# A change to a kernel

A Trainium2 kernel in Tile for eight cores. Each change is traced through the code before it is run; then its result is given, and at the end why.

## The inputs

From the reference program:

~~~python
D_MODEL = 1024
BATCH = 1
SEQ = 256
DEPTH = 1
DEC_BATCH = 1
DEC_SEQ = 1024
PAST_LEN = 128
GLA_HEADS = 4
GLA_DK = 64
GLA_DV = 128
GLA_QK_WIDTH = GLA_HEADS * GLA_DK
GLA_WIDTH = GLA_HEADS * GLA_DV
GLA_GATE_RANK = 16
GLA_GATE_TAU = 16.0
GLA_CHUNK = 64
RWKV_HEAD = 64
RWKV_WIDTH = D_MODEL - GLA_WIDTH
RWKV_HEADS = RWKV_WIDTH // RWKV_HEAD
RWKV_DECAY_RANK = 64
RWKV_AAA_RANK = 64
RWKV_GATE_RANK = 128
RWKV_GN_EPS = 64e-5
MIX_WIDTH = GLA_WIDTH + RWKV_WIDTH
GLA_SPLITS = (GLA_QK_WIDTH, GLA_QK_WIDTH, GLA_WIDTH, GLA_WIDTH, GLA_GATE_RANK, GLA_GATE_RANK)
RWKV_SPLITS = (RWKV_WIDTH, RWKV_WIDTH, RWKV_WIDTH, RWKV_DECAY_RANK, RWKV_DECAY_RANK, RWKV_AAA_RANK, RWKV_GATE_RANK)
GLA_COLS = sum(GLA_SPLITS)
RWKV_COLS = sum(RWKV_SPLITS)
IN_COLS = GLA_COLS + RWKV_COLS
D_FF = 2816
MEM_TOKENS = 256
MEM_HEADS = 4
MEM_HEAD_DIM = D_MODEL // MEM_HEADS
LN_EPS = 1e-5
DEEPNORM_ALPHA = (2.0 * DEPTH) ** 0.25
DEEPNORM_BETA = (8.0 * DEPTH) ** -0.25
~~~

## The kernel

This version passes the check below. Parts that the changes do not touch are left out, as marked.

~~~python
import math
import numpy as np
import ml_dtypes
from concourse import mybir
import concourse.bass as bass
from concourse.replica_groups import get_cc_xor_peer_info
ACT = mybir.ActivationFunctionType
ALU = mybir.AluOpType
BF = mybir.dt.bfloat16
F32 = mybir.dt.float32
HF = mybir.dt.float16
U16 = mybir.dt.uint16
P = 128
GROUPS = [list(range(8))]
ALPHA = 2.0 ** 0.25
NT = 164
NFF = 22
DECAY_SCALE = -math.exp(-0.5)
DUMP = None
def dump(name, ap):
    if DUMP is not None:
        DUMP(name, ap)
def input_shard_spec():
    return {}
def _consts():
    cols, parts, off = {}, [], 0
    def add(name, a):
        nonlocal off
        full = np.zeros((P, a.shape[1]), np.float32)
        full[: a.shape[0]] = a
        cols[name] = (off, a.shape[1])
        parts.append(full)
        off += a.shape[1]
# ... lines 34 to 63 left out
def kernel(tc, ins, outs):
    nc = tc.nc
    V, S, T, G = nc.vector, nc.scalar, nc.tensor, nc.gpsimd
# ... lines 67 to 77 left out
    with es:
# ... lines 79 to 81 left out
        def ps(shape, dt=F32, tag="ps", bufs=8):
            return psp.tile(shape, dt, name="ps_" + tag, tag=tag, bufs=bufs)
        def sb(shape, dt, name, tag=None, bufs=1):
            return pool.tile(shape, dt, name=name, tag=tag or name, bufs=bufs)
        def wtile(shape, name):
            return wpool.tile(shape, BF, name=name, tag="w", bufs=5)
        def mm(out, lhsT, rhs, start=True, stop=True, **kw):
            T.matmul(out, lhsT, rhs, start=start, stop=stop, **kw)
        def table(name):
            tc.keep_in_program_order(S.preload_act_table_set(name))
        zrhs = sb([P, 512], BF, "zrhs")
        V.memset(zrhs[:], 0.0)
        def warm(n, rhs=None):
            pw = ps([P, 512])
            for _ in range(n):
                tc.keep_in_program_order(T.matmul(pw[:], zrhs[:, 0:P] if rhs is None else rhs, zrhs[:], start=True, stop=True))
        X, XP = ins["x_sample"][0], ins["x_prompt"][0]
# ... lines 99 to 112 left out
        def C(name):
            o, n = ccols[name]
            return ct[:, o : o + n]
        edge = sb([P, 2], F32, "edge")
        nc.scalar.dma_start(out=edge[:], in_=mdram[bass.ds(pida, 1), :, :].rearrange("o p c -> (o p) c"))
        def ffn_in_load(w, c):
            wt = wtile([P, 8, 2, 256], "win")
            for h in range(2):
                nc.sync.dma_start(
                    out=wt[:, :, h, :],
                    in_=w[:, h * 2816 + c * 256 : h * 2816 + (c + 1) * 256].rearrange("(k p) f -> p k f", p=P),
                )
            return wt
# ... lines 126 to 133 left out
        row = [0, 0]
        def vec(which, name, n=None):
            t = (va, vb)[which]
            ap = ins[name][tuple(slice(None) for _ in ins[name].shape)].flatten()
            n = n or ap.shape[0]
            k = n // P
            r0 = row[which]
            (S, G)[which].dma_start(out=t[r0 : r0 + k, :], in_=ap[0 : k * P].rearrange("(r c) -> r c", c=P))
            pcol[name] = (which, r0)
            row[which] += k
# ... lines 144 to 157 left out
        pvb = sb([P, P], F32, "pvb")
        def pv(name, k=0, n=1, rows=slice(0, P)):
            which, r0 = pcol[name]
            return (pva, pvb)[which][rows, r0 + k : r0 + k + n]
# ... lines 162 to 176 left out
        def ffn(w_in, w_out, xin, n, zout):
# ... lines 178 to 189 left out
            for c in range(4):
# ... lines 191 to 201 left out
                zout(c, po)
        def layer_norm(z, n, g, b, out, eps, pre=None, fill=None):
            sq = sb([P, 8, NT], BF, "lnsq")
            s1 = ps([P, n])
# ... lines 206 to 249 left out
        def mem_load():
            nc.sync.dma_start(out=ct[:, P : 7 * P], in_=cdram[:, P : 7 * P])
            for s4 in range(4):
                src = (ins["mem_prompt"], ins["mem_sample"])[s4 // 2][0]
                nc.sync.dma_start(out=memt[s4][:], in_=src[(s4 % 2) * P : (s4 % 2 + 1) * P, :])
            for hh in range(2):
                nc.sync.dma_start(
                    out=wkv[:, :, hh * P : (hh + 1) * P],
                    in_=ins["ca_w_kv"][0][:, bass.ds(hh * 1024 + pid * P, P)].rearrange("(k p) f -> p k f", p=P),
                )
        def params():
            for t, o in ((va, pva), (vb, pvb)):
                pt = ps([P, P], BF)
                T.transpose(pt[:], t[:], ident)
                V.tensor_copy(o[:], pt[:])
        def mu_diag():
            mp0, mn0 = pcol["rwkv_mu_prev"][1], pcol["rwkv_mu_next"][1]
            cmu = sb([P, 15], F32, "cmu")
            V.tensor_tensor(cmu[:], pvb[:, mp0 : mp0 + 15], pvb[:, mn0 : mn0 + 15], ALU.add)
            V.tensor_scalar(cmu[:], cmu[:], -1.0, 1.0, ALU.mult, ALU.add)
            for j, (t, o) in enumerate(((pvb, mp0), (cmu, 0), (pvb, mn0))):
                dg = mud[j]
                for i in range(15):
                    if j == 1:
                        S.mul(dg[:, i, :], identH[:], t[:, o + i : o + i + 1])
                    else:
                        G.tensor_scalar(dg[:, i, :], identH[:], t[:, o + i : o + i + 1], None, ALU.mult)
        mag = sb([P, 4, 2], F32, "memag")
        def mem_stats(s4):
            st = sb([P, 2, 6], F32, "memst", bufs=2)
            for hh in range(2):
                V.bn_stats(st[:, hh, :], memt[s4][:, hh * 512 : (hh + 1) * 512])
            V.bn_aggr(mag[:, s4, :], st[:])
        def mem_rstd():
            V.tensor_scalar(mag[:, :, 1], mag[:, :, 1], 1e-5, None, ALU.add)
            S.activation(mag[:, :, 1], mag[:, :, 1], ACT.Ln)
            S.activation(mag[:, :, 1], mag[:, :, 1], ACT.Exp, scale=-0.5)
        def mem_trans(s4):
            mn = sb([P, 1024], HF, "memn", tag=("WU", "bk")[s4 % 2])
            V.tensor_scalar(mn[:], memt[s4][:], mag[:, s4, 0:1], mag[:, s4, 1:2], ALU.subtract, ALU.mult)
            pt = ps([P, 8, P], HF)
            for k in range(8):
                T.transpose(pt[:, k, :], mn[:, k * P : (k + 1) * P], identH[:])
            for k in range(8):
                o = mT[:, k, s4 * P : (s4 + 1) * P]
                if k % 2:
                    S.activation(o, pt[:, k, :], ACT.Identity, scale=pv("mem_ln_g", k), bias=pv("mem_ln_b", k))
                else:
                    V.tensor_scalar(o, pt[:, k, :], pv("mem_ln_g", k), pv("mem_ln_b", k), ALU.mult, ALU.add)
        def mem_k():
            pk = ps([P, 512])
            for k in range(8):
                tc.keep_in_program_order(T.matmul(pk[:], wkv[:, k, 0:P], mT[:, k, :], start=k == 0, stop=k == 7))
            S.copy(kvmine[:, 0:512], pk[:])
        def mem_v():
            pk = ps([P, 4, P])
            for t4 in range(4):
                for k in range(8):
                    tc.keep_in_program_order(T.matmul(pk[:, t4, :], mT[:, k, t4 * P : (t4 + 1) * P], wkv[:, k, P : 2 * P], start=k == 0, stop=k == 7))
            return lambda: S.copy(kvmine[:, 512:1024], pk[:].rearrange("p a b -> p (a b)"))
# ... lines 310 to 312 left out
        zrecv = sb([P, 8, NT], HF, "zrecv", tag="kt")
# ... lines 314 to 356 left out
        with tc.collective(replica_groups=GROUPS, shared_outs=[zrecv[:]], sems=4, alternate_barrier_sems=True) as cc:
# ... lines 358 to 363 left out
            for c in range(4):
                cc.wait_inc(cc.sems[c], 16, acquire=[zrecv[:, 2 * c : 2 * c + 2, :]])
        x1T = sb([P, 8, NT], HF, "x1T")
        evacs = []
        def fill():
            evacs.append(mem_v())
        def add_partner(c):
            cs = slice(2 * c, 2 * c + 2)
            V.scalar_tensor_tensor(z1[:, cs, :], zrecv[:, cs, :], 0.5 / ALPHA, z1[:, cs, :], ALU.mult, ALU.add)
# ... lines 373 to 377 left out
        evacs[0]()
        def broadcast(dst, src, sems_name, **kw):
            with tc.collective(replica_groups=GROUPS, shared_outs=[dst], sems=1) as cc:
                (recv,) = cc.sems
                inc = cc.remote_dma_broadcast_einops(dst, src, remote_sem=recv, **kw)
                cc.wait_inc(recv, inc, acquire=[dst])
        mw = ins["mix_w_in"][0]
        def wload(src, c0, n, hold=None):
            wt = wtile([P, 8, 512], "wmix")
            if hold is not None:
                V.tensor_copy(wt[0:1, 0, 0:1], hold)
            nc.sync.dma_start(out=wt[:, :, 0:n], in_=src[:, c0 : c0 + n].rearrange("(k p) f -> p k f", p=P))
            return wt
        wup = sb([P, 2, 512], BF, "wup")
        G.memset(wup[:], 0.0)
        G.dma_start(out=wup[0:64, 0, :], in_=ins["rwkv_w_up_fwd"][0])
        G.dma_start(out=wup[64:128, 1, :], in_=ins["rwkv_w_up_bwd"][0])
        w0 = sb([P, 2, 512], BF, "w0")
        G.memset(w0[:], 0.0)
        G.dma_start(out=w0[0:1, 0, :], in_=ins["rwkv_w0_fwd"][:, :])
        G.dma_start(out=w0[0:1, 1, :], in_=ins["rwkv_w0_bwd"][:, :])
        gup = sb([32, 2, 256], BF, "gup")
        G.memset(gup[:], 0.0)
        G.dma_start(out=gup[0:16, 0, :], in_=ins["gla_gate_up_fwd"][0])
        G.dma_start(out=gup[16:32, 1, :], in_=ins["gla_gate_up_bwd"][0])
        gb0 = sb([32, 2, 256], BF, "gb0")
        G.memset(gb0[:], 0.0)
        G.dma_start(out=gb0[0:1, 0, :], in_=ins["gla_gate_b_fwd"][:, :])
        G.dma_start(out=gb0[0:1, 1, :], in_=ins["gla_gate_b_bwd"][:, :])
        aup = sb([64, 512], BF, "aup")
        G.dma_start(out=aup[:], in_=ins["rwkv_a_up"][0])
        gateup = sb([P, 512], BF, "gateup")
        G.dma_start(out=gateup[:], in_=ins["rwkv_g_up"][0])
        def proj(pp, wt, c0, m):
            for k in range(8):
                mm(pp, wt[:, k, c0 : c0 + m], x1T[:, k, :], k == 0, k == 7)
        pending = []
        def flush(keep=0):
            while len(pending) > keep:
                pending.pop(0)()
        def shift(wt, c0, idx, m, n, out, out_p, then=None):
            pp = ps([m, n, NT])
            for j in range(n):
                proj(pp[:, j, :], wt, c0 + j * P, m)
            psb = sb([P, 2, NT], HF, "sh_p", bufs=3)
            S.copy(psb[0:m, 0:n, :], pp[:])
            def rest():
                pq = ps([m, n, 162])
                for j in range(n):
                    for o in range(3):
                        mm(pq[:, j, :], mud[o][0:m, idx + j, 0:m], psb[0:m, j, o : o + 162], o == 0, o == 2)
                V.tensor_copy(out, pq[:, :, 0:128])
                V.tensor_copy(out_p, pq[:, :, 130:162])
                if then is not None:
                    then()
            flush()
            pending.append(rest)
        def shift1(wt, c0, idx, m, t, then=None):
            shift(wt, c0, idx, m, 1, t[:, 0:128].unsqueeze(1), t[:, 128:160].unsqueeze(1), then)
        table("sigmoid_and_others")
        wt = wtile([P, 8, 512], "wmix")
        nc.sync.dma_start(out=wt[:, :, 0:32], in_=mw[:, 1536:1568].rearrange("(k p) f -> p k f", p=P))
        nc.sync.dma_start(out=wt[:, :, 32:352], in_=mw[:, 3104:3424].rearrange("(k p) f -> p k f", p=P))
        wdT = sb([P, 160], HF, "wdT")
        adT = sb([64, 160], HF, "adT")
        gdT = sb([P, 160], HF, "gdT")
        ggT = sb([32, 160], HF, "ggT")
        shift1(wt, 32, 12, P, wdT, lambda: S.activation(wdT[:], wdT[:], ACT.Tanh))
        shift1(wt, 160, 13, 64, adT)
        shift1(wt, 224, 14, P, gdT, lambda: S.activation(gdT[:], gdT[:], ACT.Sigmoid))
        pp = ps([32, NT])
        proj(pp[:], wt, 0, 32)
        S.copy(ggT[:, 0:128], pp[:, 1:129])
        S.copy(ggT[:, 128:160], pp[:, 131:163])
        sgS = sb([P, 2, 512], HF, "sgS")
        sgP = sb([P, 2, 512], HF, "sgP")
        G.memset(sgP[:], 0.0)
        for d in range(2):
            pp = ps([P, 512])
            mm(pp[:], wdT[:, 0:128], wup[:, d, :], True, False)
            mm(pp[:], C("row0"), w0[:, d, :], False, True)
            S.activation(sgS[:, d, :], pp[:], ACT.Sigmoid)
            pp = ps([32, 512])
            mm(pp[:], wdT[:, 128:160], wup[:, d, :], True, False)
            mm(pp[:], C("row0")[:, 0:32], w0[:, d, :], False, True)
            S.activation(sgP[0:32, d, :], pp[:], ACT.Sigmoid)
        aT = sb([P, 4, 160], HF, "aT")
        for i in range(4):
            pp = ps([P, 160])
            mm(pp[:], aup[:, i * P : (i + 1) * P], adT[:])
            S.activation(aT[:, i, :], pp[:], ACT.Sigmoid, bias=pv("rwkv_a0", i))
        fill_q = []
        def fill(n=1):
            for _ in range(n):
                if fill_q:
                    fill_q.pop(0)()
        def plain_block(c0, name, scales, hold=None):
            o = sb([P, 4, 160], HF, name)
            wt = []
            def half_(i):
                if not wt:
                    wt.append(wload(mw, c0, 512, hold))
                pp = ps([P, 2, NT])
                for j in range(2):
                    proj(pp[:, j, :], wt[0], (i + j) * P, P)
                S.mul(o[:, i : i + 2, 0:128], pp[:, :, 1:129], scales[i // 2])
                S.mul(o[:, i : i + 2, 128:160], pp[:, :, 131:163], scales[i // 2])
            fill_q.append(lambda: half_(0))
            fill_q.append(lambda: half_(2))
            return o
        def rw_block(c0, idx0, name, hold=None):
            o = sb([P, 4, 160], HF, name)
            wt = wload(mw, 1568 + c0, 512, hold)
            for i in (0, 2):
                shift(wt, i * P, idx0 + i, P, 2, o[:, i : i + 2, 0:128], o[:, i : i + 2, 128:160])
            return o
        table("natural_log_exp_and_others")
        laS = sb([P, 2, 256], HF, "laS")
        laP = sb([P, 2, 256], HF, "laP")
        G.memset(laP[:], 0.0)
        for src_, n, out_ in ((ggT[:, 0:128], 128, laS), (ggT[:, 128:160], 32, laP)):
            pp = ps([n, 2, 256])
            for d in range(2):
                mm(pp[:, d, :], src_, gup[:, d, :], True, False)
                mm(pp[:, d, :], C("row0")[0:32, 0:n], gb0[:, d, :], False, True)
            ab = sb([P, 2, 256], F32, "la_ab", bufs=2)
            S.activation(ab[0:n], pp[:], ACT.Abs)
            S.activation(ab[0:n], ab[0:n], ACT.Exp, scale=-1.0)
            S.activation(ab[0:n], ab[0:n], ACT.Ln, bias=1.0)
            V.scalar_tensor_tensor(out_[0:n], pp[:], 0.0, ab[0:n], ALU.min, ALU.subtract)
        krT = rw_block(512, 4, "krT")
        flush()
        rT = rw_block(0, 0, "rT")
        flush()
        kkT = sb([P, 4, 160], HF, "kkT")
        kq = sb([P, 4, 160], BF, "kq")
        for i in range(4):
            V.tensor_scalar(kkT[:, i, :], krT[:, i, :], pv("rwkv_k_k", i), None, ALU.mult)
        V.tensor_tensor(kq[:], kkT[:], kkT[:], ALU.mult)
        rn = sb([P, 4, 160], F32, "rn")
        for i in range(0, 4, 2):
            pp = ps([P, 2, 160])
            mm(pp[:], C("blk64"), kq[:, i : i + 2, :])
            V.tensor_scalar(rn[:, i : i + 2, :], pp[:], 1e-24, None, ALU.max)
        rnb = sb([P, 4, 160], F32, "rnb")
        S.activation(rn[:], rn[:], ACT.Ln, scale=2.0 ** 30)
        lnb = sb([P, 1], F32, "lnb")
        V.memset(lnb[:], 15.0 * math.log(2.0))
        S.activation(rnb[:], rn[:], ACT.Exp, scale=-0.5, bias=lnb[:])
        V.tensor_tensor(kkT[:], kkT[:], rnb[:], ALU.mult)
        k2T = sb([P, 4, 160], HF, "k2T")
        for i in range(4):
            ka1 = sb([P, 1], F32, "ka1", bufs=4)
            V.tensor_scalar(ka1[:], pv("rwkv_k_a", i), -1.0, 1.0, ALU.mult, ALU.add)
            V.tensor_scalar(k2T[:, i, :], aT[:, i, :], pv("rwkv_k_a", i), ka1[:], ALU.mult, ALU.add)
        V.tensor_tensor(k2T[:], k2T[:], krT[:], ALU.mult)
        nbT = sb([P, 4, 160], HF, "nbT")
        V.tensor_scalar(nbT[:], aT[:], -1.0, None, ALU.mult)
        V.tensor_tensor(nbT[:], nbT[:], kkT[:], ALU.mult)
        kvall = sb([P, 8, 1024], HF, "kvall", tag="hT")
        broadcast(kvall[:], kvmine[:], "kv", repeat="R p f -> S p R f")
        ar = sb([P, 2, 4, 2, 160], BF, "ar")
        bt = sb([P, 2, 4, 160], BF, "bt")
        kt = sb([P, 2, 4, 160], BF, "kt")
        rho = sb([P, 2, 4, 2], BF, "rho")
        for d in range(2):
            for i in range(4):
                pp = ps([P, 322])
                for which, (sg_, tri, o, n) in enumerate(((sgS, C(f"tri{d}"), 0, 128), (sgP, C(f"trip{d}"), 128, 32))):
                    l = sg_[:, d, i * P : (i + 1) * P]
                    mm(pp[:, o : o + n], l, tri[:, 0:n])
                    mm(pp[:, 160 + o : 160 + o + n], l, tri[:, n : 2 * n])
                    mm(pp[:, 320 + which : 321 + which], l, C("half")[:, 0:1])
                E = sb([P, 322], BF, "E", bufs=2)
                E2 = sb([P, 160], BF, "E2", bufs=2)
                S.activation(E[:], pp[:], ACT.Exp, scale=DECAY_SCALE)
                S.activation(E2[:], pp[:, 0:160], ACT.Exp, scale=-DECAY_SCALE)
                V.tensor_tensor(ar[:, d, i, 1, :], rT[:, i, :], E[:, 0:160], ALU.mult)
                V.tensor_tensor(ar[:, d, i, 0, :], kkT[:, i, :], E[:, 160:320], ALU.mult)
                V.tensor_tensor(bt[:, d, i, :], nbT[:, i, :], E2[:], ALU.mult)
                V.tensor_tensor(kt[:, d, i, :], k2T[:, i, :], E2[:], ALU.mult)
                V.tensor_copy(rho[:, d, i, :], E[:, 320:322])
        vT = rw_block(1024, 8, "vT")
        flush()
        sc = sb([P, 20, 4, P], HF, "sc")
        Tm = sb([P, 20, P], HF, "Tm")
        TT = sb([P, 20, P], HF, "TT")
        G.tensor_copy(Tm[:], ident.unsqueeze(1).broadcast_to([P, 20, P]))
        G.tensor_copy(TT[:], ident.unsqueeze(1).broadcast_to([P, 20, P]))
        def lvmask(l, d, n):
            return C(f"lv{l}_{d}").bitcast(U16).unsqueeze(1).broadcast_to([P, n, P])
        def half(ap, l, par):
            return ap.rearrange("p u (b q m) -> p u b q m", q=2, m=1 << l)[:, :, :, par, :]
        def lvh(l, d, par, n):
            v = C(f"lv{l}_{d}").bitcast(U16).rearrange("p (b q m) -> p b q m", q=2, m=1 << l)[:, :, par, :]
            return v.unsqueeze(1).broadcast_to([P, n, 64 >> l, 1 << l])
        def evac_scores(u, d, pp):
            dst = sc[:, u, :, :].rearrange("p a b -> p (a b)")
            V.copy_predicated(half(TT[:, u : u + 1, :], 0, 1 - d), lvh(0, 1 - d, 1 - d, 1), half(pp[:, 0:P].unsqueeze(1), 0, 1 - d))
            if u % 2 == 0:
                V.tensor_tensor(dst, pp[:], C(f"smask{d}"), ALU.mult)
            else:
                raw = sb([P, 512], F32, "scr", tag="la_ab", bufs=2)
                S.copy(raw[:], pp[:])
                G.tensor_tensor(dst, raw[:], C(f"smask{d}"), ALU.mult)
        Bt = sb([P, 20, P], BF, "Bt")
        bk = sb([P, 2, 16, 64], BF, "bk")
        vtok = sb([P, 8, 64], HF, "vtok")
        vpu = sb([P, 2, 64], HF, "vpu")
        bkbd = sb([P, 2, 4, 4, 64], BF, "bkbd")
        G.memset(bkbd[:], 0.0)
        def tok_i(i):
            pt = ps([P, 2, 3, P], BF)
            for d in range(2):
                T.transpose(pt[:, d, 0, :], ar[:, d, i, 0, 0:128], ident)
                T.transpose(pt[:, d, 1, :], bt[:, d, i, 0:128], ident)
                T.transpose(pt[:, d, 2, :], kt[:, d, i, 0:128], ident)
            for d in range(2):
                us = slice(d * 8 + 2 * i, d * 8 + 2 * i + 2)
                S.copy(Bt[:, us, 0:64], pt[:, d, 0, :].rearrange("p (a b) -> p a b", a=2))
                S.copy(bk[:, :, us, :], pt[:, d, 1:3, :].rearrange("p q (a b) -> p q a b", a=2))
        def tok_v():
            pt = ps([P, 4, P], HF)
            for i in range(4):
                T.transpose(pt[:, i, :], vT[:, i, 0:128], identH)
            S.copy(vtok[:].rearrange("p a b -> p (a b)"), pt[:].rearrange("p a b -> p (a b)"))
        def tok_p():
            pt = ps([P, 6, P], BF)
            pth = ps([P, P], HF)
            for i in range(4):
                qs = slice(i * 32, i * 32 + 32)
                for d in range(2):
                    T.transpose(pt[qs, d * 3, :], ar[:, d, i, 0, 128:160], ident)
                    T.transpose(pt[qs, d * 3 + 1, :], bt[:, d, i, 128:160], ident)
                    T.transpose(pt[qs, d * 3 + 2, :], kt[:, d, i, 128:160], ident)
                T.transpose(pth[qs, :], vT[:, i, 128:160], identH)
            S.copy(vpu[:].rearrange("p a b -> p (a b)"), pth[:])
            for d in range(2):
                V.tensor_copy(Bt[:, 16 + 2 * d : 18 + 2 * d, 0:64], pt[:, d * 3, :].rearrange("p (a b) -> p a b", a=2))
                for i in range(4):
                    qs = slice(i * 32, i * 32 + 32)
                    V.tensor_copy(bkbd[qs, :, 2 * d : 2 * d + 2, i, :], pt[qs, d * 3 + 1 : d * 3 + 3, :].rearrange("p q (a b) -> p q a b", a=2))
        for i_ in range(4):
            fill_q.append(lambda i_=i_: tok_i(i_))
        fill_q.append(tok_v)
        fill_q.append(tok_p)
        def vunit(u):
            return vtok[:, u % 8, :] if u < 16 else vpu[:, u % 2, :]
        for d in range(2):
            for h in range(8):
                i, hp = h // 2, h % 2
                hs = slice(hp * 64, hp * 64 + 64)
                pp = ps([P, 512])
                pv4 = pp[:].rearrange("p (x y c) -> p x y c", x=2, y=2)
                mm(pv4[:, :, 0, :], bt[hs, d, i, 0:128], ar[hs, d, i, :, 0:128])
                mm(pv4[:, :, 1, :], kt[hs, d, i, 0:128], ar[hs, d, i, :, 0:128])
                evac_scores(d * 8 + h, d, pp)
                if h % 2:
                    fill()
            for hp in range(2):
                hs = slice(hp * 64, hp * 64 + 64)
                pp = ps([P, 512])
                pv4 = pp[:].rearrange("p (x y c) -> p x y c", x=2, y=2)
                mm(pp[:], C("zeros")[hs, :], C("smask0")[hs, :], True, True)
                for i in range(4):
                    qs = slice(i * 32, i * 32 + 32)
                    mm(pv4[qs, :, 0, qs], bt[hs, d, i, 128:160], ar[hs, d, i, :, 128:160], False, True, skip_group_check=True, tile_position=(hp * 64, i * 32))
                    mm(pv4[qs, :, 1, qs], kt[hs, d, i, 128:160], ar[hs, d, i, :, 128:160], False, True, skip_group_check=True, tile_position=(hp * 64, i * 32))
                evac_scores(16 + d * 2 + hp, d, pp)
        fill(9)
        def rhs_v(g0):
            n = min(8, 20 - g0)
            pp = ps([P, 8, 64])
            for u in range(g0, g0 + n):
                mm(pp[:, u - g0, :], sc[:, u, 1, :], vunit(u))
            S.copy(Bt[:, g0 : g0 + n, 64:128], pp[:, 0:n, :])
        qt = sb([P, 2, 2, 160], BF, "qt")
        ktg = sb([P, 2, 2, 160], BF, "ktg")
        rhog = sb([P, 2, 2, 2], BF, "rhog")
        qkT = plain_block(0, "qkT", (0.125, 1.0), zrecv[0:1, 7, 0:1])
        def gla_E(d, i):
            pp = ps([P, 162])
            for which, (la_, tri, o, n) in enumerate(((laS, C(f"tri{d}"), 0, 128), (laP, C(f"trip{d}"), 128, 32))):
                l = la_[:, d, i * P : (i + 1) * P]
                mm(pp[:, o : o + n], l, tri[:, 0:n])
                mm(pp[:, 160 + which : 161 + which], l, C("half")[:, 0:1])
            E = sb([P, 162], BF, "Eg", bufs=2)
            E2 = sb([P, 160], BF, "E2g", bufs=2)
            S.activation(E[:], pp[:], ACT.Exp, scale=1.0 / 16)
            S.activation(E2[:], pp[:, 0:160], ACT.Exp, scale=-1.0 / 16)
            G.tensor_tensor(qt[:, d, i, :], qkT[:, i, :], E[:, 0:160], ALU.mult)
            G.tensor_tensor(ktg[:, d, i, :], qkT[:, 2 + i, :], E2[:], ALU.mult)
            G.tensor_copy(rhog[:, d, i, :], E[:, 160:162])
        for d_ in range(2):
            for i_ in range(2):
                fill_q.append(lambda d_=d_, i_=i_: gla_E(d_, i_))
        vgT = plain_block(512, "vgT", (1.0, 1.0))
        ga = sb([P, 2, 2, 2, P], HF, "ga")
        gap_ = sb([64, 2, 2, 64], HF, "gap")
        def gla_A(hp):
            hs = slice(hp * 64, hp * 64 + 64)
            pp = ps([P, 2, 2, P])
            for d in range(2):
                for i in range(2):
                    mm(pp[:, d, i, :], ktg[hs, d, i, 0:128], qt[hs, d, i, 0:128])
            raw = sb([P, 512], F32, "scr", tag="la_ab", bufs=2)
            S.copy(raw[:], pp[:].rearrange("p a b c -> p (a b c)"))
            rv = raw[:].rearrange("p (a b c) -> p a b c", a=2, b=2)
            for d in range(2):
                G.tensor_tensor(ga[:, hp, d, :, :], rv[:, d], C(f"smask{d}")[:, 256:512].rearrange("p (a b) -> p a b", a=2), ALU.mult)
        def gla_Ap(hp):
            hs = slice(hp * 64, hp * 64 + 64)
            pp = ps([64, 2, 64])
            mm(pp[:].rearrange("p a b -> p (a b)"), C("zeros")[hs, 0:64], C("zeros")[hs, 0:128], True, True)
            for d in range(2):
                for i in range(2):
                    qs = slice(i * 32, i * 32 + 32)
                    mm(pp[qs, d, qs], ktg[hs, d, i, 128:160], qt[hs, d, i, 128:160], False, True, skip_group_check=True, tile_position=(hp * 64, i * 32))
            raw = sb([64, 2, 64], F32, "scrp", bufs=2)
            S.copy(raw[:], pp[:])
            for d in range(2):
                G.tensor_tensor(gap_[:, hp, d, :], raw[:, d, :], C(f"gpm{d}")[0:64, :], ALU.mult)
        kgt = sb([P, 2, 4, 64], BF, "kgt")
        vgt = sb([P, 4, P], HF, "vgt")
        kgb = sb([64, 2, 2, 2, 64], BF, "kgb", tag="kkT")
        vgp = sb([64, 2, P], HF, "vgp")
        G.memset(kgb[:], 0.0)
        def gla_k():
# ... lines 706 to 711 left out
            for i in range(2):
                qs = slice(i * 32, i * 32 + 32)
                for d in range(2):
                    T.transpose(pt[qs, d, :], ktg[:, d, i, 128:160], ident)
            for i in range(2):
                qs = slice(i * 32, i * 32 + 32)
                S.copy(kgb[qs, :, :, i, :], pt[qs, 0:2, :].rearrange("p d (a b) -> p d a b", a=2))
        def gla_v():
            pth = ps([P, 4, P], HF)
            for i in range(4):
                T.transpose(pth[:, i, :], vgT[:, i, 0:128], identH[:])
            S.copy(vgt[:], pth[:])
            pth = ps([64, 2, P], HF)
            for i in range(2):
                qs = slice(i * 32, i * 32 + 32)
                for hp in range(2):
                    T.transpose(pth[qs, hp, :], vgT[:, 2 * i + hp, 128:160], identH[:])
            S.copy(vgp[:], pth[:])
        for hp_ in range(2):
            fill_q.append(lambda hp_=hp_: gla_A(hp_))
            fill_q.append(lambda hp_=hp_: gla_Ap(hp_))
        fill_q.append(gla_k)
        fill_q.append(gla_v)
        for g_ in range(0, 20, 8):
            fill_q.append(lambda g_=g_: rhs_v(g_))
        gateT = sb([P, 4, 160], HF, "gateT")
        bon = sb([P, 4, 160], HF, "bon")
        bonv = sb([P, 4, 160], HF, "bonv")
        G.tensor_tensor(kq[:], rT[:], k2T[:], ALU.mult)
        for i in range(4):
            G.tensor_scalar(bon[:, i, :], kq[:, i, :], pv("rwkv_r_k", i), None, ALU.mult)
        def bonus(i):
            pp = ps([P, 2, 160])
            mm(pp[:], C("blk64"), bon[:, i : i + 2, :])
            S.copy(bonv[:, i : i + 2, :], pp[:])
            G.tensor_tensor(bonv[:, i : i + 2, :], bonv[:, i : i + 2, :], vT[:, i : i + 2, :], ALU.mult)
        def gate_i(i):
            pp = ps([P, 2, 160])
            for j in range(2):
                mm(pp[:, j, :], gateup[:, (i + j) * P : (i + j + 1) * P], gdT[:])
            S.copy(gateT[:, i : i + 2, :], pp[:])
        for i_ in (0, 2):
            fill_q.append(lambda i_=i_: bonus(i_))
            fill_q.append(lambda i_=i_: gate_i(i_))
        ggn = plain_block(1024, "ggn", (1.0, 1.0))
        Xb = sb([P, 20, P], HF, "Xb")
        G.memset(Xb[:], 0.0)
        tgroups = [[(0, 8, 0)], [(8, 8, 1)], [(16, 2, 0), (18, 2, 1)]]
        for l in range(7):
            act = [g_ for g_ in tgroups if not (g_[0][0] >= 16 and l >= 5)]
            def tview(t):
                return t[:].rearrange("p u (b m) -> p u b m", m=1 << l)
            for parts in act:
                nn = sum(p_[1] for p_ in parts)
                u00 = parts[0][0]
                px = ps([P, nn, 64])
                for u0, n, d in parts:
                    for u in range(u0, u0 + n):
                        mm(px[:, u - u00, :], sc[:, u, 0, :], half(Tm[:, u : u + 1, :], l, d)[:, 0])
                for u0, n, d in parts:
                    if l == 0:
                        V.copy_predicated(half(Tm[:, u0 : u0 + n, :], l, d), lvh(l, d, d, n), tview(px)[:, u0 - u00 : u0 - u00 + n])
                    else:
                        S.copy(half(Xb[:, u0 : u0 + n, :], l, d), tview(px)[:, u0 - u00 : u0 - u00 + n])
                if l:
                    fill()
            if l == 0:
                continue
            for parts in act:
                last = l == 6 or (parts[0][0] >= 16 and l == 4)
                nn = sum(p_[1] for p_ in parts)
                u00 = parts[0][0]
                if not last:
                    pa = ps([P, nn, 64])
                    for u0, n, d in parts:
                        for u in range(u0, u0 + n):
                            mm(pa[:, u - u00, :], TT[:, u, :], half(Xb[:, u : u + 1, :], l, d)[:, 0])
                    for u0, n, d in parts:
                        V.copy_predicated(half(Tm[:, u0 : u0 + n, :], l, d), lvh(l, d, d, n), tview(pa)[:, u0 - u00 : u0 - u00 + n])
                pb = ps([P, nn, 64])
                for u0, n, d in parts:
                    for u in range(u0, u0 + n):
                        mm(pb[:, u - u00, :], Xb[:, u, :], half(TT[:, u : u + 1, :], l, 1 - d)[:, 0])
                for u0, n, d in parts:
                    V.copy_predicated(half(TT[:, u0 : u0 + n, :], l, 1 - d), lvh(l, 1 - d, 1 - d, n), tview(pb)[:, u0 - u00 : u0 - u00 + n])
                fill()
        fill(99)
        groups = [(0, 4, 0), (8, 4, 1), (4, 4, 0), (12, 4, 1), (16, 2, 0), (18, 2, 1)]
        WU = sb([P, 20, P], BF, "WU")
        for u0, n, d in groups:
            pp = ps([P, n, P])
            for u in range(u0, u0 + n):
                mm(pp[:, u - u0, :], TT[:, u, :], Bt[:, u, :])
            S.copy(WU[:, u0 : u0 + n, :], pp[:])
        FS = 388
        send1 = sb([P, 8, FS], BF, "send1", tag="Tm")
        recv1 = sb([P, 8, FS], BF, "recv1", tag="TT")
        G.memset(send1[:, :, 387:388], 0.0)
        rid = sb([P, 8, 64], BF, "rid", tag="aT")
        for hp in range(2):
            G.tensor_copy(rid[hp * 64 : hp * 64 + 64, :, :], ident[hp * 64 : hp * 64 + 64, hp * 64 : hp * 64 + 64].unsqueeze(1).broadcast_to([64, 8, 64]))
        for sq_ in range(2):
            pm_ = ps([P, 8, 64])
            mm(pm_[:].rearrange("p a b -> p (a b)"), ident, rid[:].rearrange("p a b -> p (a b)"), True, True)
            pg_ = ps([P, 8, 64])
            for d in range(2):
                ds_ = slice(d * 64, d * 64 + 64)
                for h in range(8):
                    i, hp = h // 2, h % 2
                    u = d * 8 + h if sq_ == 0 else 16 + d * 2 + hp
                    btk = bk[:, 0, u, :] if sq_ == 0 else bkbd[:, 0, d * 2 + hp, i, :]
                    ktk = bk[:, 1, u, :] if sq_ == 0 else bkbd[:, 1, d * 2 + hp, i, :]
                    mm(pm_[ds_, h, :], WU[:, u, 0:64], btk, False, True, skip_group_check=True)
                    mm(pg_[ds_, h, :], btk, WU[:, u, 64:128], True, False)
# ... lines 826 to 852 left out
        QT = sb([P, 8, 160], BF, "QT", tag="Bt")
        for h0 in (0, 4):
# ... lines 855 to 863 left out
        pp = ps([P, 2, 4, 32])
        for d in range(2):
            ds_ = slice(d * 64, d * 64 + 64)
            for hp in range(2):
                u = 16 + d * 2 + hp
                mm(pp[ds_, hp, :, :], WU[:, u, 0:64], sc[:, u, 2, :].rearrange("p (a b) -> p a b", a=4), True, False)
                mm(pp[ds_, hp, :, :], ident[:, hp * 64 : hp * 64 + 64], ar[:, d, :, 1, 128:160], False, True)
        S.copy(QT[:, :, 128:160].rearrange("p (i q) t -> p q i t", q=2), pp[:])
        qsh = sb([P, 4, 160], BF, "qsh", tag="bon")
# ... lines 873 to 889 left out
        for m in range(7):
            for d in range(2):
                ds_ = slice(d * 64, d * 64 + 64)
                n = m if d == 0 else 7 - m
                nx = m + 1 if d == 0 else 6 - m
                ci = min(n, nx)
                pp = ps([P, 2, 64])
                for sq_ in range(2):
                    o = sq_ * 129
                    mm(pp[ds_, sq_, :], rid[ds_, 0, :], recv1[ds_, n, o + 64 : o + 128], True, m == 0)
                    if m:
                        mm(pp[ds_, sq_, :], recv1[ds_, n, o : o + 64], send2[ds_, n, sq_ * 64 : sq_ * 64 + 64], False, True)
                V.tensor_tensor(send2[ds_, nx, 0:128].rearrange("p (a b) -> p a b", a=2), pp[ds_, :, :],
                                cp[ds_, ci, :].unsqueeze(2).broadcast_to([64, 2, 64]), ALU.mult)
                kv = recv1[ds_, n, 258:386]
                if m == 0:
                    S.mul(send2[ds_, nx, 128:256], kv, cpg[ds_, ci : ci + 1])
                    V.tensor_copy(Fg[ds_, 0, :], kv)
                else:
                    cprev = ci - 1 if d == 0 else ci + 1
                    V.scalar_tensor_tensor(Fg[ds_, m % 2, :], Fg[ds_, (m - 1) % 2, :], cpg[ds_, cprev : cprev + 1], kv, ALU.mult, ALU.add)
                    S.mul(send2[ds_, nx, 128:256], Fg[ds_, m % 2, :], cpg[ds_, ci : ci + 1])
        broadcast(recv2[:], send2[:], "a2a2", rearrange="R p S f -> S p R f")
        table("sigmoid_and_others")
        sgm = sb([P, 4, 160], HF, "sgm", tag="rnb")
        S.activation(sgm[:], ggn[:], ACT.Sigmoid)
        table("natural_log_exp_and_others")
        for i in range(4):
            V.scalar_tensor_tensor(ggn[:, i, :], ggn[:, i, :], pv("gla_norm_g", i), sgm[:, i, :], ALU.mult, ALU.mult)
        py = ps([P, 4, P])
        pyp = ps([P, 4, 32])
        for hp in range(2):
            os_ = slice(hp * 64, hp * 64 + 64)
            for i in range(4):
                h = 2 * i + hp
                for d in range(2):
                    u = d * 8 + h
                    mm(py[os_, i, :], WU[:, u, 64:128], sc[:, u, 2, :], d == 0, False)
                    mm(py[os_, i, :], vtok[:, h, :], sc[:, u, 3, :], False, False)
                mm(py[os_, i, :], recv2[:, h, 0:64], QT[:, h, 0:128], False, True)
            for d in range(2):
                u = 16 + d * 2 + hp
                mm(pyp[os_, :, :].rearrange("p a b -> p (a b)"), WU[:, u, 64:128], sc[:, u, 2, :], d == 0, True, skip_group_check=True)
                mm(pyp[os_, :, :].rearrange("p a b -> p (a b)"), vpu[:, hp, :], sc[:, u, 3, :], False, True, skip_group_check=True)
            for i in range(4):
                h = 2 * i + hp
                mm(pyp[os_, i, :], recv2[:, h, 64:128], QT[:, h, 128:160], False, True, skip_group_check=True)
        yT = sb([P, 4, 160], HF, "yT", tag="krT")
        yq = sb([P, 4, 160], BF, "yq", tag="rT")
        S.copy(yT[:, :, 0:128], py[:])
        S.copy(yT[:, :, 128:160], pyp[:])
# ... lines 941 to 943 left out
        for h in range(4):
            i, hp = h // 2, h % 2
            for d in range(2):
                mm(po[:, h, :], vgt[:, h, :], ga[:, hp, d, i, :], d == 0, False)
            mm(po[:, h, :], recv2[:, h * 2, 128:256], qsh[:, h, 0:128], False, True)
        for hp in range(2):
            for d in range(2):
                mm(pop[:].rearrange("p (i q) t -> p q i t", q=2)[:, hp], vgp[:, hp, :], gap_[:, hp, d, :].rearrange("p (a b) -> p a b", a=2), hp == 0 and d == 0, True, skip_group_check=True)
        for h in range(4):
            mm(pop[:, h, :], recv2[:, h * 2 + 1, 128:256], qsh[:, h, 128:160], False, True, skip_group_check=True)
        oT = sb([P, 4, 160], HF, "oT", tag="kkT")
        oq = sb([P, 4, 160], BF, "oq", tag="kq")
        S.copy(oT[:, :, 0:128], po[:])
        S.copy(oT[:, :, 128:160], pop[:])
        V.tensor_tensor(oq[:], oT[:], oT[:], ALU.mult)
        mixT = sb([P, 8, 160], HF, "mixT")
        lr = sb([P, 4, 160], F32, "lr", tag="rn")
        lrb = sb([P, 4, 160], HF, "lrb", tag="nbT")
        eps_t = sb([P, 2], F32, "eps_t")
# ... lines 963 to 993 left out
        def square_proj(w, src, evac):
            for c in range(2):
                wt = wload(w, c * 512, 512)
                for j2 in range(2):
                    pp = ps([P, 2, 160])
                    for j in range(2):
                        for k in range(8):
                            mm(pp[:, j, :], wt[:, k, (j2 * 2 + j) * P : (j2 * 2 + j + 1) * P], src[:, k, :], k == 0, k == 7)
                    evac(c * 4 + j2 * 2, pp)
        z2 = sb([P, 8, NT], HF, "z")
        def z_mix(k0, pp):
            V.scalar_tensor_tensor(z2[:, k0 : k0 + 2, 0:128], pp[:, :, 0:128], 1.0 / ALPHA, x1T[:, k0 : k0 + 2, 1:129], ALU.mult, ALU.add)
            V.scalar_tensor_tensor(z2[:, k0 : k0 + 2, 128:160], pp[:, :, 128:160], 1.0 / ALPHA, x1T[:, k0 : k0 + 2, 131:163], ALU.mult, ALU.add)
# ... lines 1007 to 1038 left out
        PT = sb([P, 4, 2, 160], HF, "PT", tag="ar")
# ... lines 1040 to 1060 left out
        def z_ca(k0, pp):
            V.scalar_tensor_tensor(z3[:, k0 : k0 + 2, 0:160], pp[:], 1.0 / ALPHA, x2T[:, k0 : k0 + 2, :], ALU.mult, ALU.add)
# ... lines 1063 to 1068 left out
        def z_ffn2(c, po):
            V.scalar_tensor_tensor(z4[:, 2 * c : 2 * c + 2, 0:160], po[:], 0.5 / ALPHA, x3T[:, 2 * c : 2 * c + 2, :], ALU.mult, ALU.add)
# ... lines 1071 to 1076 left out
        yph = [wpool.tile([32, 4, 1024], BF, name=f"ypa{i}", tag="w", bufs=5) for i in range(2)]
        NPC = 4
        CW = 1024 // NPC
# ... lines 1080 to 1116 left out
~~~

## The check

Each version is built for the chip and then run in the instruction-level simulator with its race detector on. The run must end, and the outputs must be finite and agree with the reference within bounds. A version can fail by a data race, a semaphore race, a deadlock, NaN or inf, wrong values, a read of memory that it has not written, or a refusal by the build. The simulator fills memory that was never written with NaN and refuses most reads of bytes that still belong to an earlier tile. Tile gives a tile its slot at its first write; tiles of one tag take their slots in the order in which the code first writes them, while other ready work may be reordered; a deadlock over slots is found when the kernel is built. The race detector takes semaphore waits and drains, with what follows from them, as order. Queue order serves between TensorE's matmuls and transposes, except in the row-tile case below; on another engine it does not order a compute instruction's write after an earlier compute instruction's read, whatever the distance. It also counts as data races, when nothing orders them, two engines on one PSUM bank and 32-partition quadrant, reads included; two matmuls from different row tiles of one tiling mode into one bank and quadrant; and two Pool instructions in which different Q7 cores both read or both write the same 16 partitions, the cores being counted from each operand's start partition. A wait on an engine's compute instruction covers its earlier compute instructions. Most reads of SBUF or PSUM bytes last written under another tensor's name are refused, padding included.

## Change 1, to the kernel above

~~~diff
--- before.py
+++ after.py
@@ -449,6 +449,7 @@
         proj(pp[:], wt, 0, 32)
         S.copy(ggT[:, 0:128], pp[:, 1:129])
         S.copy(ggT[:, 128:160], pp[:, 131:163])
+        flush()
         sgS = sb([P, 2, 512], HF, "sgS")
         sgP = sb([P, 2, 512], HF, "sgP")
         G.memset(sgP[:], 0.0)
@@ -485,10 +486,12 @@
             fill_q.append(lambda: half_(0))
             fill_q.append(lambda: half_(2))
             return o
-        def rw_block(c0, idx0, name, hold=None):
+        def rw_block(c0, idx0, name, mid=None):
             o = sb([P, 4, 160], HF, name)
-            wt = wload(mw, 1568 + c0, 512, hold)
+            wt = wload(mw, 1568 + c0, 512)
             for i in (0, 2):
+                if i and mid is not None:
+                    mid()
                 shift(wt, i * P, idx0 + i, P, 2, o[:, i : i + 2, 0:128], o[:, i : i + 2, 128:160])
             return o
         table("natural_log_exp_and_others")
@@ -506,34 +509,36 @@
             S.activation(ab[0:n], ab[0:n], ACT.Ln, bias=1.0)
             V.scalar_tensor_tensor(out_[0:n], pp[:], 0.0, ab[0:n], ALU.min, ALU.subtract)
         krT = rw_block(512, 4, "krT")
-        flush()
-        rT = rw_block(0, 0, "rT")
-        flush()
         kkT = sb([P, 4, 160], HF, "kkT")
         kq = sb([P, 4, 160], BF, "kq")
-        for i in range(4):
-            V.tensor_scalar(kkT[:, i, :], krT[:, i, :], pv("rwkv_k_k", i), None, ALU.mult)
-        V.tensor_tensor(kq[:], kkT[:], kkT[:], ALU.mult)
         rn = sb([P, 4, 160], F32, "rn")
-        for i in range(0, 4, 2):
-            pp = ps([P, 2, 160])
-            mm(pp[:], C("blk64"), kq[:, i : i + 2, :])
-            V.tensor_scalar(rn[:, i : i + 2, :], pp[:], 1e-24, None, ALU.max)
-        rnb = sb([P, 4, 160], F32, "rnb")
-        S.activation(rn[:], rn[:], ACT.Ln, scale=2.0 ** 30)
+        k2T = sb([P, 4, 160], HF, "k2T")
+        nbT = sb([P, 4, 160], HF, "nbT")
         lnb = sb([P, 1], F32, "lnb")
         V.memset(lnb[:], 15.0 * math.log(2.0))
-        S.activation(rnb[:], rn[:], ACT.Exp, scale=-0.5, bias=lnb[:])
-        V.tensor_tensor(kkT[:], kkT[:], rnb[:], ALU.mult)
-        k2T = sb([P, 4, 160], HF, "k2T")
-        for i in range(4):
-            ka1 = sb([P, 1], F32, "ka1", bufs=4)
-            V.tensor_scalar(ka1[:], pv("rwkv_k_a", i), -1.0, 1.0, ALU.mult, ALU.add)
-            V.tensor_scalar(k2T[:, i, :], aT[:, i, :], pv("rwkv_k_a", i), ka1[:], ALU.mult, ALU.add)
-        V.tensor_tensor(k2T[:], k2T[:], krT[:], ALU.mult)
-        nbT = sb([P, 4, 160], HF, "nbT")
-        V.tensor_scalar(nbT[:], aT[:], -1.0, None, ALU.mult)
-        V.tensor_tensor(nbT[:], nbT[:], kkT[:], ALU.mult)
+        def kk_1():
+            for i in range(4):
+                V.tensor_scalar(kkT[:, i, :], krT[:, i, :], pv("rwkv_k_k", i), None, ALU.mult)
+            V.tensor_tensor(kq[:], kkT[:], kkT[:], ALU.mult)
+            for i in range(4):
+                ka1 = sb([P, 1], F32, "ka1", bufs=4)
+                V.tensor_scalar(ka1[:], pv("rwkv_k_a", i), -1.0, 1.0, ALU.mult, ALU.add)
+                V.tensor_scalar(k2T[:, i, :], aT[:, i, :], pv("rwkv_k_a", i), ka1[:], ALU.mult, ALU.add)
+            V.tensor_tensor(k2T[:], k2T[:], krT[:], ALU.mult)
+            V.tensor_scalar(nbT[:], aT[:], -1.0, None, ALU.mult)
+        def kk_2():
+            for i in range(0, 4, 2):
+                pp = ps([P, 2, 160])
+                mm(pp[:], C("blk64"), kq[:, i : i + 2, :])
+                V.tensor_scalar(rn[:, i : i + 2, :], pp[:], 1e-24, None, ALU.max)
+            S.activation(rn[:], rn[:], ACT.Ln, scale=2.0 ** 30)
+            S.activation(rn[:], rn[:], ACT.Exp, scale=-0.5, bias=lnb[:])
+            V.tensor_tensor(kkT[:], kkT[:], rn[:], ALU.mult)
+            V.tensor_tensor(nbT[:], nbT[:], kkT[:], ALU.mult)
+        rT = rw_block(0, 0, "rT", kk_1)
+        pending.append(kk_2)
+        vT = rw_block(1024, 8, "vT")
+        flush()
         kvall = sb([P, 8, 1024], HF, "kvall", tag="hT")
         broadcast(kvall[:], kvmine[:], "kv", repeat="R p f -> S p R f")
         ar = sb([P, 2, 4, 2, 160], BF, "ar")
@@ -548,17 +553,18 @@
                     mm(pp[:, o : o + n], l, tri[:, 0:n])
                     mm(pp[:, 160 + o : 160 + o + n], l, tri[:, n : 2 * n])
                     mm(pp[:, 320 + which : 321 + which], l, C("half")[:, 0:1])
-                E = sb([P, 322], BF, "E", bufs=2)
-                E2 = sb([P, 160], BF, "E2", bufs=2)
+                E = sb([P, 322], BF, "E", bufs=4)
+                E2 = sb([P, 160], BF, "E2", bufs=4)
                 S.activation(E[:], pp[:], ACT.Exp, scale=DECAY_SCALE)
                 S.activation(E2[:], pp[:, 0:160], ACT.Exp, scale=-DECAY_SCALE)
-                V.tensor_tensor(ar[:, d, i, 1, :], rT[:, i, :], E[:, 0:160], ALU.mult)
                 V.tensor_tensor(ar[:, d, i, 0, :], kkT[:, i, :], E[:, 160:320], ALU.mult)
                 V.tensor_tensor(bt[:, d, i, :], nbT[:, i, :], E2[:], ALU.mult)
-                V.tensor_tensor(kt[:, d, i, :], k2T[:, i, :], E2[:], ALU.mult)
-                V.tensor_copy(rho[:, d, i, :], E[:, 320:322])
-        vT = rw_block(1024, 8, "vT")
-        flush()
+                G.tensor_tensor(ar[:, d, i, 1, :], rT[:, i, :], E[:, 0:160], ALU.mult)
+                G.tensor_tensor(kt[:, d, i, :], k2T[:, i, :], E2[:], ALU.mult)
+                G.tensor_copy(rho[:, d, i, :], E[:, 320:322])
+        qkT = plain_block(0, "qkT", (0.125, 1.0), zrecv[0:1, 7, 0:1])
+        vgT = plain_block(512, "vgT", (1.0, 1.0))
+        ggn = plain_block(1024, "ggn", (1.0, 1.0))
         sc = sb([P, 20, 4, P], HF, "sc")
         Tm = sb([P, 20, P], HF, "Tm")
         TT = sb([P, 20, P], HF, "TT")
@@ -571,15 +577,55 @@
         def lvh(l, d, par, n):
             v = C(f"lv{l}_{d}").bitcast(U16).rearrange("p (b q m) -> p b q m", q=2, m=1 << l)[:, :, par, :]
             return v.unsqueeze(1).broadcast_to([P, n, 64 >> l, 1 << l])
-        def evac_scores(u, d, pp):
-            dst = sc[:, u, :, :].rearrange("p a b -> p (a b)")
-            V.copy_predicated(half(TT[:, u : u + 1, :], 0, 1 - d), lvh(0, 1 - d, 1 - d, 1), half(pp[:, 0:P].unsqueeze(1), 0, 1 - d))
-            if u % 2 == 0:
-                V.tensor_tensor(dst, pp[:], C(f"smask{d}"), ALU.mult)
+        def evac_ab(u0, n, d, pp):
+            V.tensor_tensor(sc[:, u0 : u0 + n, 0, :], pp, C(f"smask{d}")[:, 0:P].unsqueeze(1).broadcast_to([P, n, P]), ALU.mult)
+            V.copy_predicated(half(TT[:, u0 : u0 + n, :], 0, 1 - d), lvh(0, 1 - d, 1 - d, n), half(pp, 0, 1 - d))
+        def special(pp, hp, d, lhs, which):
+            hs = slice(hp * 64, hp * 64 + 64)
+            for i in range(4):
+                qs = slice(i * 32, i * 32 + 32)
+                mm(pp[qs, qs], lhs[hs, d, i, 128:160], ar[hs, d, i, which, 128:160], False, True, skip_group_check=True, tile_position=(hp * 64, i * 32))
+        for d in range(2):
+            for h0 in (0, 4):
+                pp = ps([P, 4, P])
+                for h in range(h0, h0 + 4):
+                    i, hp = h // 2, h % 2
+                    hs = slice(hp * 64, hp * 64 + 64)
+                    mm(pp[:, h - h0, :], bt[hs, d, i, 0:128], ar[hs, d, i, 0, 0:128])
+                evac_ab(d * 8 + h0, 4, d, pp[:])
+                fill()
+        pp = ps([P, 4, P])
+        mm(pp[:].rearrange("p a b -> p (a b)"), C("zeros"), zrhs[:])
+        for d in range(2):
+            for hp in range(2):
+                special(pp[:, d * 2 + hp, :], hp, d, bt, 0)
+        for d in range(2):
+            evac_ab(16 + 2 * d, 2, d, pp[:, 2 * d : 2 * d + 2, :])
+        fill(2)
+        def rest_scores(u):
+            pp = ps([P, 3, P])
+            if u < 16:
+                d, h = u // 8, u % 8
+                i, hp = h // 2, h % 2
+                hs = slice(hp * 64, hp * 64 + 64)
+                mm(pp[:, 0:3:2, :], kt[hs, d, i, 0:128], ar[hs, d, i, :, 0:128])
+                mm(pp[:, 1, :], bt[hs, d, i, 0:128], ar[hs, d, i, 1, 0:128])
+            else:
+                d, hp = (u - 16) // 2, u % 2
+                mm(pp[:].rearrange("p a b -> p (a b)"), C("zeros"), zrhs[:, 0:384])
+                special(pp[:, 0, :], hp, d, kt, 0)
+                special(pp[:, 1, :], hp, d, bt, 1)
+                special(pp[:, 2, :], hp, d, kt, 1)
+            dst = sc[:, u, 1:4, :].rearrange("p a b -> p (a b)")
+            mask = C(f"smask{d}")[:, P : 4 * P]
+            if u % 3 == 2:
+                V.tensor_tensor(dst, pp[:].rearrange("p a b -> p (a b)"), mask, ALU.mult)
             else:
                 raw = sb([P, 512], F32, "scr", tag="la_ab", bufs=2)
-                S.copy(raw[:], pp[:])
-                G.tensor_tensor(dst, raw[:], C(f"smask{d}"), ALU.mult)
+                S.copy(raw[:, 0:384], pp[:].rearrange("p a b -> p (a b)"))
+                G.tensor_tensor(dst, raw[:, 0:384], mask, ALU.mult)
+        for u_ in range(20):
+            fill_q.append(lambda u_=u_: rest_scores(u_))
         Bt = sb([P, 20, P], BF, "Bt")
         bk = sb([P, 2, 16, 64], BF, "bk")
         vtok = sb([P, 8, 64], HF, "vtok")
@@ -623,28 +669,6 @@
         fill_q.append(tok_p)
         def vunit(u):
             return vtok[:, u % 8, :] if u < 16 else vpu[:, u % 2, :]
-        for d in range(2):
-            for h in range(8):
-                i, hp = h // 2, h % 2
-                hs = slice(hp * 64, hp * 64 + 64)
-                pp = ps([P, 512])
-                pv4 = pp[:].rearrange("p (x y c) -> p x y c", x=2, y=2)
-                mm(pv4[:, :, 0, :], bt[hs, d, i, 0:128], ar[hs, d, i, :, 0:128])
-                mm(pv4[:, :, 1, :], kt[hs, d, i, 0:128], ar[hs, d, i, :, 0:128])
-                evac_scores(d * 8 + h, d, pp)
-                if h % 2:
-                    fill()
-            for hp in range(2):
-                hs = slice(hp * 64, hp * 64 + 64)
-                pp = ps([P, 512])
-                pv4 = pp[:].rearrange("p (x y c) -> p x y c", x=2, y=2)
-                mm(pp[:], C("zeros")[hs, :], C("smask0")[hs, :], True, True)
-                for i in range(4):
-                    qs = slice(i * 32, i * 32 + 32)
-                    mm(pv4[qs, :, 0, qs], bt[hs, d, i, 128:160], ar[hs, d, i, :, 128:160], False, True, skip_group_check=True, tile_position=(hp * 64, i * 32))
-                    mm(pv4[qs, :, 1, qs], kt[hs, d, i, 128:160], ar[hs, d, i, :, 128:160], False, True, skip_group_check=True, tile_position=(hp * 64, i * 32))
-                evac_scores(16 + d * 2 + hp, d, pp)
-        fill(9)
         def rhs_v(g0):
             n = min(8, 20 - g0)
             pp = ps([P, 8, 64])
@@ -654,7 +678,6 @@
         qt = sb([P, 2, 2, 160], BF, "qt")
         ktg = sb([P, 2, 2, 160], BF, "ktg")
         rhog = sb([P, 2, 2, 2], BF, "rhog")
-        qkT = plain_block(0, "qkT", (0.125, 1.0), zrecv[0:1, 7, 0:1])
         def gla_E(d, i):
             pp = ps([P, 162])
             for which, (la_, tri, o, n) in enumerate(((laS, C(f"tri{d}"), 0, 128), (laP, C(f"trip{d}"), 128, 32))):
@@ -671,7 +694,6 @@
         for d_ in range(2):
             for i_ in range(2):
                 fill_q.append(lambda d_=d_, i_=i_: gla_E(d_, i_))
-        vgT = plain_block(512, "vgT", (1.0, 1.0))
         ga = sb([P, 2, 2, 2, P], HF, "ga")
         gap_ = sb([64, 2, 2, 64], HF, "gap")
         def gla_A(hp):
@@ -753,7 +775,6 @@
         for i_ in (0, 2):
             fill_q.append(lambda i_=i_: bonus(i_))
             fill_q.append(lambda i_=i_: gate_i(i_))
-        ggn = plain_block(1024, "ggn", (1.0, 1.0))
         Xb = sb([P, 20, P], HF, "Xb")
         G.memset(Xb[:], 0.0)
         tgroups = [[(0, 8, 0)], [(8, 8, 1)], [(16, 2, 0), (18, 2, 1)]]
@@ -774,7 +795,7 @@
                     else:
                         S.copy(half(Xb[:, u0 : u0 + n, :], l, d), tview(px)[:, u0 - u00 : u0 - u00 + n])
                 if l:
-                    fill()
+                    fill(2 if len(fill_q) > 12 else 1)
             if l == 0:
                 continue
             for parts in act:
@@ -911,7 +932,7 @@
                     S.mul(send2[ds_, nx, 128:256], Fg[ds_, m % 2, :], cpg[ds_, ci : ci + 1])
         broadcast(recv2[:], send2[:], "a2a2", rearrange="R p S f -> S p R f")
         table("sigmoid_and_others")
-        sgm = sb([P, 4, 160], HF, "sgm", tag="rnb")
+        sgm = sb([P, 4, 160], HF, "sgm", tag="rn")
         S.activation(sgm[:], ggn[:], ACT.Sigmoid)
         table("natural_log_exp_and_others")
         for i in range(4):
~~~

### Trace

1. The diff, in order.
 - After the `ggT` copies a `flush()` is added, touching `pending` only.
 - `rw_block` swaps `hold` for `mid`, called before its second `shift`.
 - The key block becomes `kk_1` and `kk_2`: `kkT`, `kq`, `rn`, `k2T`, `nbT`, `lnb`; `rnb` disappears, and `vT` moves up.
 - `E` and `E2` go to `bufs=4`; three products move from V to G.
 - `qkT`, `vgT` and `ggn` move up, ahead of the score code.
 - `evac_scores` is replaced by `evac_ab`, `special` and `rest_scores`; the old score loop and `fill(9)` are removed.
 - The Neumann-style level loop fills two at a time while `len(fill_q) > 12`.
 - `sgm` moves from tag "rnb" to "rn".

2. Deferred work in `pending`. Does `kk_1` read `krT` before it is whole? `rw_block(512, ...)` leaves the `rest` of heads 2 and 3 pending. In `rw_block(0, 0, "rT", kk_1)` the first `shift` calls `flush()`, which runs that `rest`; then its own is appended. At `i = 2`, `mid()` runs after that, so all four columns of `krT` are written. `aT` is written long before. Then `pending` holds the second `rT` rest and `kk_2`; the first `shift` of `vT` pops both in that order, and the `flush()` after it pops the last `vT` rest. `kkT`, `nbT`, `rT`, `k2T` and `vT` are all written before the `ar` loop traces. Likewise the added early `flush()` runs the `gdT` rest and its Sigmoid, whose table set is still loaded. Closed.

3. `S.activation(rn[:], rn[:], ACT.Exp, ...)` works in place, as the `Ln` line before it does. `kkT` is multiplied by `rn`, and `nbT` by `kkT` after. The value is the same as with `rnb`.

4. Tag "rn", in the printed lines: `rn`, then `sgm`, then `lr`, first written in that code order. The last reader of `rn` is `kk_2`; the printed readers of `sgm` are the `ggn` lines, traced before any write of `lr` in the left-out part could be expected. `sgm` is 4 x 160 x 2 = 1280 bytes in a 2560-byte slot. No cycle shows.

5. Pool products. `G.tensor_tensor(ar[:, d, i, 1, :], rT, E)`, the `kt` product and the `rho` copy have SBUF operands only, so GpSimd may execute them. All start at partition 0 and span 128 rows, so each Q7 core keeps to its own 16 partitions; no two cores share any. `E` has 322 x 2 = 644 bytes and `E2` 320, so two more of each add about 2 KiB; `rnb` gives 2560 bytes back. Space closes.

6. `fill_q` order. The six `plain_block` halves come first: `qkT` 2, `vgT` 2, `ggn` 2. The first score loop calls `fill()` four times and `fill(2)` follows, so all six are gone before `rest_scores` is queued. Then 20 `rest_scores`, 4 `tok_i`, `tok_v`, `tok_p`, 4 `gla_E`, and so on down to `rhs_v`, which reads `sc[:, u, 1, :]`, `vtok` and `vpu` from entries queued earlier. `gla_E` reads `qkT`, already complete. `fill(99)` drains the rest before `WU`. The weight tiles of tag "w" are first written at pop time in code order. Nothing is read early.

7. `evac_ab` operands: `pp` is PSUM, the mask SBUF, so one PSUM input on V. `sc[:, u0:u0+n, 0, :]` and `pp` are both [128, n, 128]. `TT` holds the identity from the `G.tensor_copy` before `copy_predicated` writes into it. The level loop reads only `sc[:, u, 0, :]`, written here. `C("zeros")` has 128 columns, since the old `mm(pp[:], C("zeros")[hs, :], ...)` filled 128 output partitions, and `zrhs` is a BF [128, 512] zero tile. Legal shapes.

8. PSUM banks of the first score loop. The lines: `pp = ps([P, 4, P])`, then `for h in range(h0, h0 + 4)` with `hs = slice(hp * 64, hp * 64 + 64)` and `mm(pp[:, h - h0, :], bt[hs, d, i, 0:128], ar[hs, d, i, 0, 0:128])`. `pp` has 4 x 128 x 4 = 2048 bytes, exactly one bank. By hand, d = 0, h0 = 0:
 - h = 0: i 0, hp 0, operands on partitions 0-63, columns 0-127.
 - h = 1: i 0, hp 1, operands on partitions 64-127, columns 128-255.
 - h = 2: rows 0-63, columns 256-383.
 - h = 3: rows 64-127, columns 384-511.
 The contraction is 64 rows, so the row position follows the operands' start partition: row tiles 0 and 64, both with all 128 output columns, of one tiling mode. All four write partitions 0-127 of one bank.

9. Does anything order h = 0 against h = 1? Both are TensorE instructions on one queue, and no semaphore stands between them; the next engine access is `evac_ab`, after all four. Queue order serves on TensorE except across row tiles of one tiling mode that write one bank and quadrant. The Trainium skill's PSUM page says that different row tiles may not access one PSUM bank at the same time, that software must synchronise them, and that two such writes into one bank and quadrant raise the collision error or give silently wrong sums. Disjoint columns do not help, since the clash is by bank and quadrant. Nothing here separates them.

10. Did the removed code meet the same situation? There, each head had its own `pp = ps([P, 512])` with a single `hs`, and each special unit had its own tile per `hp`, with even the zeroing matmul cut to `C("zeros")[hs, :]`. `gla_A` and `gla_Ap` also keep one tile per `hp`. So the row tiles went into separate banks, and the change merges them.

11. The second merged tile. `pp = ps([P, 4, P])` gets `special(pp[:, d * 2 + hp, :], hp, d, bt, 0)` for hp = 0 and 1, with `tile_position=(hp * 64, i * 32)`. For i = 0, positions (0, 0) and (64, 0) both write partitions 0-31 of that bank, with other heads' positions between them: the same fault again. The full-height zeroing matmul is another tiling mode, which this rule does not name. In `rest_scores`, each `pp` has one `hp`, so it holds a single row tile and closes. Its `pp[:, 0:3:2, :]` takes slots 0 and 2, matched by two `ar` planes; slot 1 gets `bt` with plane 1, in line with `smask` columns 128-511.

12. Weighing. Deferred order, tags, Pool operands and shapes close. The pair h = 0 and h = 1 of the first score tile is adjacent in the stream, has no wait on any schedule, and the race detector counts exactly that pair. The build has no printed reason to refuse it. The forecast is a data race in PSUM, met at the first `evac_ab` tile and repeated at the special tile.

Verdict before the run: it fails with a data race (chance of passing: 6 in 100).

### Result

The version failed with a data race.

~~~text
concourse.bass_interp.WorkerRaceCondition: Worker process crashed during simulation: 1 (exit code 1), 2 (exit code 1), 3 (exit code 1), 4 (exit code 1), 5 (exit code 1), 6 (exit code 1), 7 (exit code 1), 8 (exit code 1)
Worker 1 raised bass_rust.PsumBankConflict: PSUM bank conflict (core 0): PE WRITE(ps_ps_1898) and the earlier PE WRITE(ps_ps_1898) both use PSUM bank 2, partitions 0-31, and nothing orders them: the earlier instruction is PE instruction #1304 and engine PE is only synchronized with PE instructions through #1218. PSUM collision: two Tensor Engine matmuls from different row tiles (stationary operands at SBUF partitions 0 and 64, tiling mode 64x128) write the same PSUM bank quadrant (partitions 0-127 and 0-127) without ordering. The PE array runs different row tiles of one tiling mode concurrentl [cut]
Prior Instruction I-1899 :  PE Matmult out=[dt.float32@ps_ps_1898_set:[[512, 128], [1, 128]]] in=[dt.bfloat16@ar_1758_set:[[2560, 64], [1, 128]], dt.bfloat16@bt_1759_set:[[1280, 64], [1, 128]]] start_tensor_calc=True stop_tensor_calc=True tile_size=(64, 128) tile_position=(0, 0) ldweights=False  layer=timed_kernel
Current Instruction I-1900 :  PE Matmult out=[dt.float32@ps_ps_1898_set+128:[[512, 128], [1, 128]]] in=[dt.bfloat16@ar_1758_set+163840:[[2560, 64], [1, 128]], dt.bfloat16@bt_1759_set+81920:[[1280, 64], [1, 128]]] start_tensor_calc=True stop_tensor_calc=True tile_size=(64, 128) tile_position=(64, 0) ldweights=False  layer=timed_kernel
Prior Instruction Traceback:
File "kernel.py", line 594, in kernel
mm(pp[:, h - h0, :], bt[hs, d, i, 0:128], ar[hs, d, i, 0, 0:128])
File "kernel.py", line 89, in mm
T.matmul(out, lhsT, rhs, start=start, stop=stop, **kw)
~~~

## Trying a fix

Steps 8 and 9 found it: I-1899 and I-1900, tile positions (0, 0) and (64, 0), share `ps_ps_1898` in bank 2. The message's end is cut. Each tile must hold one `hp`; the special tile of step 11 needs the same.

~~~diff
--- before.py
+++ after.py
@@ -579,6 +579,7 @@
             return v.unsqueeze(1).broadcast_to([P, n, 64 >> l, 1 << l])
         def evac_ab(u0, n, d, pp):
-            V.tensor_tensor(sc[:, u0 : u0 + n, 0, :], pp, C(f"smask{d}")[:, 0:P].unsqueeze(1).broadcast_to([P, n, P]), ALU.mult)
-            V.copy_predicated(half(TT[:, u0 : u0 + n, :], 0, 1 - d), lvh(0, 1 - d, 1 - d, n), half(pp, 0, 1 - d))
+            us = slice(u0, u0 + 2 * n - 1, 2)
+            V.tensor_tensor(sc[:, us, 0, :], pp, C(f"smask{d}")[:, 0:P].unsqueeze(1).broadcast_to([P, n, P]), ALU.mult)
+            V.copy_predicated(half(TT[:, us, :], 0, 1 - d), lvh(0, 1 - d, 1 - d, n), half(pp, 0, 1 - d))
         def special(pp, hp, d, lhs, which):
             hs = slice(hp * 64, hp * 64 + 64)
@@ -587,19 +588,18 @@
                 mm(pp[qs, qs], lhs[hs, d, i, 128:160], ar[hs, d, i, which, 128:160], False, True, skip_group_check=True, tile_position=(hp * 64, i * 32))
         for d in range(2):
-            for h0 in (0, 4):
+            for hp in range(2):
+                hs = slice(hp * 64, hp * 64 + 64)
                 pp = ps([P, 4, P])
-                for h in range(h0, h0 + 4):
-                    i, hp = h // 2, h % 2
-                    hs = slice(hp * 64, hp * 64 + 64)
-                    mm(pp[:, h - h0, :], bt[hs, d, i, 0:128], ar[hs, d, i, 0, 0:128])
-                evac_ab(d * 8 + h0, 4, d, pp[:])
+                for i in range(4):
+                    mm(pp[:, i, :], bt[hs, d, i, 0:128], ar[hs, d, i, 0, 0:128])
+                evac_ab(d * 8 + hp, 4, d, pp[:])
                 fill()
-        pp = ps([P, 4, P])
-        mm(pp[:].rearrange("p a b -> p (a b)"), C("zeros"), zrhs[:])
-        for d in range(2):
-            for hp in range(2):
-                special(pp[:, d * 2 + hp, :], hp, d, bt, 0)
-        for d in range(2):
-            evac_ab(16 + 2 * d, 2, d, pp[:, 2 * d : 2 * d + 2, :])
+        for hp in range(2):
+            pp = ps([P, 2, P])
+            mm(pp[:].rearrange("p a b -> p (a b)"), C("zeros"), zrhs[:, 0:256])
+            for d in range(2):
+                special(pp[:, d, :], hp, d, bt, 0)
+            for d in range(2):
+                evac_ab(16 + 2 * d + hp, 1, d, pp[:, d : d + 1, :])
         fill(2)
         def rest_scores(u):
~~~

Each score tile now holds four heads of one `hp`, so one row tile; slot i belongs to unit `d * 8 + hp + 2 * i`, which the step-2 slice of `sc` and `TT` addresses. The special tiles split likewise, units 16 to 19 once each. Four `fill()` calls remain, and one more PSUM tile rotates through the eight slots. The risk left is the strided predicated write, or a later fault that this early stop hid, such as one in `rest_scores`. A pass is likely. Chance of passing: 85 in 100.

The patched version passed the check.

The run confirms the fix in the simulator, with no chip run. It cures the fault: matmuls of one tiling mode that share one of these tiles' banks now share a row tile, and no order is added. It gives up the single special tile: two tiles, two zeroing matmuls and four special `evac_ab` calls replace one, one and two. "Each tile must hold one `hp`" is too strict: an ordering wait would also do. The special-tile hunk was not tested alone.

## Why change 1 failed

The Trainium skill's PSUM page decides the case: software must keep matmuls from different row tiles of one tiling mode out of one bank and quadrant at the same time. Queue order does not do that, and disjoint columns do not help. Before the change one `pp` per head or per `hp` kept the row tiles in separate banks. The hazard is real on the chip: the page records error 1004 at four or more fp32 columns per matmul; these write 128.

The trace in hindsight. Steps 8 and 9 decided it, and step 10 rightly found one `hs` per `pp` in the removed loop. Step 1 counts three products moved to G where the diff moves two products and the `rho` copy, as step 5 has it. Step 2 speaks of the `rest` of heads 2 and 3; it is that of the 128-row blocks 2 and 3 of `krT`, which by `i, hp = h // 2, h % 2` are heads 4 to 7, and its order stands. Step 11's second place, the merged special tile, was not reached in the failing run, and the patched version no longer has it. The patched version keeps the early `flush()`, the `kk_1`/`kk_2` split, the Pool products, the fill order and the tag move, so its pass supports steps 2 to 6 in the simulator. Step 4's remark on `lr` rested on left-out lines. The patched version also keeps the full-height zeroing matmul with `C("zeros")` in front of the `special` matmuls, there and in `rest_scores`, and the check accepted it, in line with step 11's remark on another tiling mode.

To carry over. When a change packs several matmul outputs into one PSUM tile, list the start partition of each matmul's operands: matmuls from different row tiles of one tiling mode, such as 64-row operands at 0 and at 64, whose outputs share a quadrant need separate banks, or a wait or an explicit drain between them, however disjoint their columns.
